# A change to a kernel

A Trainium2 kernel in raw Bass. Each change is traced through the code before it is run; then its result is given, and at the end why.

## The inputs

From the reference program:

~~~python
D_MODEL = 1024
BATCH = 1
SEQ = 512
DEPTH = 1
DEC_BATCH = 8
DEC_SEQ = 1
PAST_LEN = 4096
PAGE_SIZE = 128
N_META = 16
POOL_WIDTH = D_MODEL // 2
POOL_WINDOWS = (2, 4, 8, 16)
N_POOL_GROUPS = len(POOL_WINDOWS)
POOL_GROUP = POOL_WIDTH // N_POOL_GROUPS
POOL_STATE = max(POOL_WINDOWS) - 1
HEAD_DIM = 64
N_HEADS = (D_MODEL // 2) // HEAD_DIM
N_KV_HEADS = 2
GQA_GROUP = N_HEADS // N_KV_HEADS
ATTN_WIDTH = N_HEADS * HEAD_DIM
KV_WIDTH = N_KV_HEADS * HEAD_DIM
MIX_WIDTH = POOL_WIDTH + ATTN_WIDTH
IN_WIDTH = POOL_WIDTH + ATTN_WIDTH + 2 * KV_WIDTH
WINDOW = 128
BLOCK = 128
ROPE_DIM = HEAD_DIM // 4
ROPE_THETA = 500000.0
D_FF = ((8 * D_MODEL // 3 + 127) // 128) * 128
EPS = 1e-6
SCALE = HEAD_DIM ** -0.5
NEG_INF = -1e30
kernel_name = 'hymba_pool_swa_sink_macaron_step'
_drawn_inputs = setup_inputs
def setup_inputs(seed: int = 0) -> dict:
    key = jax.random.key(seed)
    ks = jax.random.split(key, 24)
    nrm = lambda k, shape, scale: scale * jax.random.normal(k, shape, jnp.float32)
    gain = lambda k, shape: 1.0 + 0.05 * jax.random.normal(k, shape, jnp.float32)
    n_win = min(WINDOW, PAST_LEN)
    return {
        'x_prompt': nrm(ks[0], (BATCH, SEQ, D_MODEL), 1.0),
        'x_sample': nrm(ks[1], (DEC_BATCH, DEC_SEQ, D_MODEL), 1.0),
        'state_pool': nrm(ks[2], (DEPTH, DEC_BATCH, POOL_STATE, POOL_WIDTH), 1.0),
        'cache_k': nrm(ks[3], (DEPTH, DEC_BATCH, n_win, N_KV_HEADS, HEAD_DIM), 1.0),
        'cache_v': nrm(ks[4], (DEPTH, DEC_BATCH, n_win, N_KV_HEADS, HEAD_DIM), 1.0),
        'meta_tokens': nrm(ks[5], (N_META, D_MODEL), 1.0),
        'ffn1_norm': gain(ks[6], (DEPTH, D_MODEL)),
        'ffn1_w_gate': nrm(ks[7], (DEPTH, D_MODEL, D_FF), D_MODEL ** -0.5),
        'ffn1_w_up': nrm(ks[8], (DEPTH, D_MODEL, D_FF), D_MODEL ** -0.5),
        'ffn1_w_down': nrm(ks[9], (DEPTH, D_FF, D_MODEL), D_FF ** -0.5),
        'mix_norm': gain(ks[10], (DEPTH, D_MODEL)),
        'w_in': nrm(ks[11], (DEPTH, D_MODEL, IN_WIDTH), D_MODEL ** -0.5),
        'q_norm': gain(ks[12], (DEPTH, HEAD_DIM)),
        'k_norm': gain(ks[13], (DEPTH, HEAD_DIM)),
        'attn_sinks': nrm(ks[14], (DEPTH, N_HEADS), 1.0),
        'pool_w': nrm(ks[15], (DEPTH, N_POOL_GROUPS, POOL_GROUP, POOL_GROUP), POOL_GROUP ** -0.5),
        'pool_scale': gain(ks[16], (DEPTH, POOL_WIDTH)),
        'w_out': nrm(ks[17], (DEPTH, MIX_WIDTH, D_MODEL), MIX_WIDTH ** -0.5),
        'ffn2_norm': gain(ks[18], (DEPTH, D_MODEL)),
        'ffn2_w_gate': nrm(ks[19], (DEPTH, D_MODEL, D_FF), D_MODEL ** -0.5),
        'ffn2_w_up': nrm(ks[20], (DEPTH, D_MODEL, D_FF), D_MODEL ** -0.5),
        'ffn2_w_down': nrm(ks[21], (DEPTH, D_FF, D_MODEL), D_FF ** -0.5),
    }
def setup_inputs(seed=0):
    import zlib
    import numpy as np
    out = dict(_drawn_inputs(seed))
    spreads = {}
    factors = {'q_norm': 8.0, 'attn_sinks': 8.0, 'ffn2_norm': 3.401}
    for name, (base, spread) in spreads.items():
        noise = np.random.default_rng([zlib.crc32(name.encode()), seed]).standard_normal(out[name].shape)
        drawn = base * np.exp(spread * noise) if base else spread * noise
        out[name] = __import__('jax').numpy.asarray(drawn.astype(out[name].dtype))
    for name, factor in factors.items():
        out[name] = (out[name] * factor).astype(out[name].dtype)
    return out
~~~

## The kernel

This version passes the check below. Parts that the changes do not touch are left out, as marked.

~~~python
import math
from contextlib import ExitStack
import numpy as np
import concourse.bass as bass
from concourse import mybir
ALU = mybir.AluOpType
ACT = mybir.ActivationFunctionType
F32 = mybir.dt.float32
F32R = mybir.dt.float32r
BF16 = mybir.dt.bfloat16
AX = mybir.AxisListType.X
P = 128
D = 1024
KD = D // P
F = 2816
KF = F // P
META, SEQ, NDEC = 16, 512, 8
TP = META + SEQ
NT = TP + NDEC
NH_ALL = NT // 2
NOUT = SEQ + NDEC
NH_OUT = NOUT // 2
HD = 64
HEADS, KVH = 8, 2
GQ = HEADS // KVH
WIN = 128
POOLW = 512
NG = 4
WINDOWS = (2, 4, 8, 16)
GROUPS = (3, 2, 1, 0)
STATE = 15
BLKS = 5
CUT = 3 * P
PAD = (-META) % P
NBLK = (PAD + TP) // P
QT = SEQ // P
PAST = 4096
ROPE = HD // 4
EPS = 1e-6
SCALE = HD ** -0.5
NEG = -1e30
LOWEST = -3e38
G_POOL, G_Q, G_K = 3 * KD, 3 * KD + NG, 3 * KD + NG + 1
N_GAIN = G_K + 1
C_SINK = N_GAIN
C_DSINK = C_SINK + HEADS
C_IDENT = C_DSINK + 1
N_FIXED = C_IDENT + P
RAW = 3
PLAIN = (4, 1)
PARTS = ((4, 7, 7), (7, 7, 7))
TILES = (8, 7, 7)
AT = (0, 8, 15)
KC = KD // 2
BLK = KC * P
IN_UNITS, OUT_UNITS = 10, KD
U_A1 = 0
U_B1 = U_A1 + 2 * PLAIN[0]
U_IN = U_B1 + 3 * KD
U_OUT = U_IN + IN_UNITS
U_A2 = U_OUT + OUT_UNITS
U_B2 = U_A2 + 2 * PLAIN[1]
U_END = U_B2 + 3 * KD
PROD = {"P1": (0, 0), "P7": (1, 5), "P6": (2, 6), "P2": (3, 2), "P5": (4, 4), "P3": (5, 3), "P4": (6, 1)}
FIRST_STEP = ("P1", "P7", "P6", "P2", "P5")
LATER_STEP = ("P1", "P7", "P3", "P6", "P4", "P2", "P5")
MIX = ["k", "v", "q0", "q1", "q2", "q3", "u0", "u1", "u2", "u3"]
PAIR_USES = ["k", "v", "q0", "q1", "q2", "q3", "u0", "u1", "P0", "u2", "P1", "u3", "P2", "P3"]
PAIR1 = {"v", "q1", "q3"}
NORM_AT = (1, 2, 6)
SQSUM_AT = (0, KD - 1, 2 * (KD - 1))
WARM = 5
PIECES = ((0, 2), (2, 4), (4, 8))
BEFORE_X = {0: ((0, 0),), 1: ((1, 0),), 2: ((0, 1), (1, 1)), 4: ((0, 2), (1, 2))}
ORDER = (0, 2, 4, 6, 1, 3, 5, 7)
def tiles_of(u):
    for b in (U_B1, U_B2):
        if b <= u < b + 3 * KD:
            return TILES[(u - b) // KD]
    return KD
def unit_no(s, p, i=0):
    return sum(PARTS[0]) * s + sum(PARTS[s][:p]) + i
def product_no(s, p, i, name):
    n, at = PARTS[s][p], 7 * unit_no(s, p)
    if name in ("P3", "P4"):
        if i == n - 1:
            return at + 7 * n - (name == "P3")
        return at + 5 + 7 * i + LATER_STEP.index(name) + 1
    if i == 0:
        return at + FIRST_STEP.index(name) + 1
    return at + 5 + 7 * (i - 1) + LATER_STEP.index(name) + 1
def uses_before(s, p, i):
    done = [(t, q, j) for t in range(2) for q in range(3) for j in range(PARTS[t][q]) if j % 3 == i % 3]
    return done.index((s, p, i))
def build(nc, a):
# ... lines 96 to 98 left out
    ARENA = (nc.sbuf_usable_end - base) // 32 * 32 - 32
    ctx.enter_context(nc.sbuf_tensor("arena", [P, ARENA // 4], F32))
    def place(name, shape, dt=F32, offset=None):
        size = int(np.prod(shape[1:])) * (2 if dt == BF16 else 4)
        size = (size + 31) // 32 * 32
        o = at[0] if offset is None else offset
        if offset is None:
            at[0] += size
            assert at[0] <= ARENA, (name, at[0])
        return nc.alloc_sbuf_tensor_at(name, list(shape), dt, offset=base + o), o + size
    xT, _ = place("xT", [P, KD, NT])
    xhi_at = at[0]
    xhi7, _ = place("xhi7", [P, KC, 7 * NH_ALL], F32R)
    xlo_at = at[0]
    xlo7, _ = place("xlo7", [P, KC, 7 * NH_ALL], F32R)
    xfull, _ = place("xfull", [P, KC, 7 * NH_ALL], offset=xlo_at)
# ... lines 115 to 117 left out
    hhi, _ = place("hhi", [P, TILES[0], NT], F32R)
    hlo, _ = place("hlo", [P, TILES[0], NT], F32R)
    h_end = at[0]
    w_at = at[0]
    full, raw_at = place("full", [P, 3, 7, BLK])
    raw_at = w_at + 7 * BLK * 4
    wlo7, _ = place("wlo7", [P, 3, 7, BLK], F32R, offset=w_at)
    whi7_at = at[0]
    whi7, _ = place("whi7", [P, 2, 7, BLK], F32R)
    w_end = at[0]
    raw, o = place("raw", [P, RAW, KD, P], offset=raw_at)
    whi, o = place("whi", [P, 2, KD, P], F32R, offset=o)
    wlo, o = place("wlo", [P, 2, KD, P], F32R, offset=o)
    assert o <= whi7_at
    rstd, _ = place("rstd", [P, NT])
    gate, _ = place("gate", [P, NT])
    act_gate, _ = place("act_gate", [P, NT])
    hid, _ = place("hid", [P, NT])
    upn_at = at[0]
    upn, _ = place("upn", [P, NT])
    p1c, _ = place("p1c", [P, NH_ALL])
    u2c, _ = place("u2c", [P, 2, NH_ALL])
    u4c, _ = place("u4c", [P, NH_ALL])
    t4, t4_end = place("t4", [P, KC, NH_ALL])
    prob, prob_end = place("prob", [P, 2, GQ, 2 * P], offset=upn_at)
    assert prob_end <= t4_end
    sq, _ = place("sq", [P, NT])
    sqsum, _ = place("sqsum", [P, NT])
    fixed, _ = place("fixed", [P, N_FIXED])
    ones, _ = place("ones", [P, 1])
    headsel, _ = place("headsel", [P, 2])
    nrm, _ = place("nrm", [P, 2, 2 * BLKS])
    qnrm, _ = place("qnrm", [P, 2, GQ * QT * KVH])
    dnrm, _ = place("dnrm", [HD, 2])
    eps64, _ = place("eps64", [P, 1])
    mask, _ = place("mask", [P, 2, 2 * P])
    eps, _ = place("eps", [P, 1])
    warm, _ = place("warm", [P, 1])
    dsum, _ = place("dsum", [P, NDEC])
    small, _ = place("small", [P, 2, 32])
    nsink, _ = place("nsink", [P, HEADS + 1])
    ngain, _ = place("ngain", [P, 3 * KD])
# ... lines 160 to 197 left out
    knrm, _ = place("knrm", [P, BLKS, P], offset=o)
# ... lines 199 to 205 left out
    ybuf, _ = place("ybuf", [P, 2, NOUT], offset=xhi_at)
    pooled_out = act_gate[:, 0:NOUT]
    ps = ctx.enter_context(nc.psum_tensor("ps", [P, 8, 512], F32))
# ... lines 209 to 213 left out
    def xbank(s, p, i):
        return 0 if (PARTS[s][p] - 1 - i) % 2 else 6
    def chain_bank(s, p, i, n):
        return ps[:, xbank(s, p, i), 0:n]
    def pair_bank(s, p, i, n):
        return ps[:, xbank(s, p, i) + 1, 0:n]
    def single_bank(n):
        return ps[:, 4, 0:n]
    def sem(name):
        return ctx.enter_context(nc.semaphore(name))
# ... lines 224 to 238 left out
    rstd_ready = sem("rstd_ready")
# ... lines 240 to 287 left out
    ohi_ready = sem("ohi_ready")
    olo_ready = sem("olo_ready")
    dnmax_ready = sem("dnmax_ready")
    dexp_ready = sem("dexp_ready")
    dprob_ready = sem("dprob_ready")
    dohi_ready = sem("dohi_ready")
    dolo_ready = sem("dolo_ready")
    y_sent = [sem("y_sent0"), sem("y_sent1")]
    mix_sent = sem("mix_sent")
    a_loaded = [sem(f"a_loaded{r}") for r in range(3)]
    b_loaded = [sem(f"b_loaded{r}") for r in range(3)]
    c_loaded = [sem(f"c_loaded{r}") for r in range(3)]
    added = sem("added")
    products = sem("products")
    s2_made = sem("s2_made")
    s4_made = sem("s4_made")
    hi_ready = [sem(f"hi_ready{r}") for r in range(3)]
    lo_ready = [sem(f"lo_ready{r}") for r in range(3)]
    p1_kept = sem("p1_kept")
    u2_kept = sem("u2_kept")
    u4_kept = sem("u4_kept")
    c11_summed = sem("c11_summed")
    gate0_scaled = sem("gate0_scaled")
    gate1_scaled = sem("gate1_scaled")
    up0_taken = sem("up0_taken")
    up1_taken = sem("up1_taken")
    silu0_ready = sem("silu0_ready")
    silu1_ready = sem("silu1_ready")
    hid_made = sem("hid_made")
    x_added = sem("x_added")
    ngain_made = sem("ngain_made")
    xe_ready = sem("xe_ready")
    t1_made = sem("t1_made")
    t2_made = sem("t2_made")
    t4_made = sem("t4_made")
    thi_ready = sem("thi_ready")
    tlo_ready = sem("tlo_ready")
    t4hi_ready = sem("t4hi_ready")
    t4lo_ready = sem("t4lo_ready")
    E_A1 = 0
    E_B1 = E_A1 + 2 * PLAIN[0]
    E_MIX = E_B1 + 3 * KD
    E_OUT = E_MIX + len(PAIR_USES)
# ... lines 331 to 334 left out
    E_USE = {u: E_MIX + i for i, u in enumerate(PAIR_USES)}
    before = {}
    for i, u in enumerate(PAIR_USES):
        prev = [v for v in PAIR_USES[:i] if pair_of[v] == pair_of[u]]
        before[u] = E_USE[prev[-1]] + 1 if prev else E_MIX - 1 + pair_of[u]
    filled = {u: i + 1 for i, u in enumerate(extra)}
    summed_at = {0: 4, 1: 7, 2: 9, 3: 10}
    STAGES = [dict(s=0, ua=U_A1, ub=U_B1, ea=E_A1, eb=E_B1, c0=0, n=NH_ALL),
              dict(s=1, ua=U_A2, ub=U_B2, ea=E_A2, eb=E_B2, c0=META, n=NH_OUT)]
    def whi_of(c):
        return {2: whi_u2, U_OUT + 2: whi3}.get(c, whi[:, c % 2, :, :])
    def wlo_of(c):
        return {2: wlo_u2, U_OUT + 2: wlo3}.get(c, wlo[:, c % 2, :, :])
    def blocks(n):
        return [(o, o // CUT, o % CUT) for o in (0, P, 2 * P, 3 * P)] + [(2 * n - P, 1, 2 * n - P - CUT)]
    def cut(n):
        return (0, 0, CUT), (1, CUT, 2 * n)
    def halves(tile2d, n):
        return tile2d.rearrange("p (s n) -> p s n", n=n)
    def gain(g, d):
        return gains[:, g * KD + d:g * KD + d + 1]
    def x_pair(t, d, n):
        return t[:, d // 2, (d % 2) * 2 * n:(d % 2 + 1) * 2 * n]
    def tokens(t, pr, slot, n, slots=1):
        return t[:, pr, slot * n:(slot + slots) * n]
    def head_of(i, k):
        return k // 2, 2 * (i // QT) + k % 2
    def two_by_two(v):
        return v.rearrange("p (g j) -> p g j", g=KVH)
    def step_sinks(v, i):
        return two_by_two(v)[:, :, 2 * (i // QT):2 * (i // QT) + 2]
    def qscale(i, k):
        g, j = head_of(i, k)
        c = (j * QT + i % QT) * KVH + g
        return qnrm[:, 1, c:c + 1]
    def squares(d):
        return (sq, hid)[d % 2] if d else sqsum
# ... lines 372 to 374 left out
        def load(c, src, at):
            if c >= RAW:
                sp.wait_ge(wlo_ready, c - RAW + 1)
            w = tiles_of(c) * P
            sp.dma_start(raw[:, c % RAW, 0:tiles_of(c), :].rearrange("p t c -> p (t c)"), src[:, at:at + w]
                         ).then_inc(raw_loaded[c % RAW], 16)
        def load_plain(s, u):
            load(STAGES[s]["ua"] + u, a[f"gu{s + 1}"], u * KD * P)
        def load_down(s, p, d):
            if d == 0:
                sp.wait_ge(products, product_no(s, p, PARTS[s][p] - 3, "P4"))
            load(STAGES[s]["ub"] + p * KD + d, a[f"d{s + 1}"], (AT[p] * KD + d * TILES[p]) * P)
# ... lines 387 to 399 left out
        def later_units(s, p, last):
            sp.wait_ge(wlo_ready, last + 1)
            sp.wait_ge(unit_done, last)
            load_unit(s, p, 1)
            sp.wait_ge(unit_done, last + 1)
            for i in range(2, PARTS[s][p]):
                load_unit(s, p, i)
        def downs(s, p):
            for d in range(KD):
                load_down(s, p, d)
                if d == 3 and p < 2:
                    load_unit(s, p + 1, 0)
        def load_piece(c, j):
            lo, hi = PIECES[j]
            sp.dma_start(raw[:, c, lo:hi, :].rearrange("p t c -> p (t c)"), a["gu1"][:, (c * KD + lo) * P:(c * KD + hi) * P]
                         ).then_inc(raw_loaded[c] if j == 2 else piece_loaded[c][j], 16)
# ... lines 416 to 432 left out
        def load_in(m):
            load(U_IN + m, a["w_in"], m * KD * P)
        def send_partner(x):
            c0, n = (0, NH_ALL) if x == 0 else (META, NH_OUT)
            sp.wait_ge(zg_ready, x + 1)
            sp.wait_ge(pads_zero, 5)
            half = ROPE // 2
            for h in range(0, P, HD):
                for to, src in ((h, h + half), (h + half, h)):
                    sp.dma_start(partner[to:to + half, x % 2, c0:c0 + 2 * n],
                                 zg[src:src + half, x % 2, c0:c0 + 2 * n]).then_inc(partner_there[x % 2], 16)
# ... lines 444 to 483 left out
    def _(pe):
# ... lines 485 to 498 left out
        def chunk(k):
            return (k % 2) * KC + k // 2
        def x_split(n):
            return lambda k, lo, h: x_pair(xlo7 if lo else xhi7, k, n)[:, h * n:(h + 1) * n]
        def columns(hi, lo_t, c0, n):
            return lambda k, lo, h: (lo_t if lo else hi)[:, k, c0 + h * n:c0 + (h + 1) * n]
        flat = nsum.rearrange("p s n -> p (s n)")
        def warm_up():
            pe.wait_ge(zeros_made, 1)
            for _ in range(WARM):
                nc.tensor.matmul(nsum[:, 0, 0:2 * P], hid[:, 0:P], hid[:, 0:2 * P], start=True, stop=True)
# ... lines 510 to 533 left out
        def norm_sums(i, c0, n):
            src = sqsum
            if i == 0:
                pe.wait_ge(sqx_summed, KD - 1)
                src = sqx[:, 0, :]
            else:
                pe.wait_ge(sqsum_ready, SQSUM_AT[i])
            for b, (o, _, _) in enumerate(blocks(n)):
                last = nc.tensor.matmul(nsum[:, 0, b:b + 1], src[:, c0 + o:c0 + o + P], ones[:, :], start=True, stop=True)
            last.then_inc(nsum_filled, 1)
        def norm_spread(i, c0, n, inv):
            pe.wait_ge(inv_ready, inv)
            for b, (_, h, o) in enumerate(blocks(n)):
                last = nc.tensor.transpose(nsum[:, h, o:o + P], nrm[:, 1, b:b + 1].to_broadcast([P, P]), ident[:, :])
            last.then_inc(spread, 1)
        def plain_products_1():
            n = NH_ALL
            def plain(c, dst, ks=None):
                product(c, dst, KD, x_split(n), n, None, ks, chunk)
# ... lines 553 to 561 left out
            for f in (2, 3):
                for j in range(2):
                    pe.wait_ge(evacuated, E_A1 + 2 * f + j - (3 if f == 2 else 1))
                    plain(2 * f + j, pair[j])
        def plain_products_2():
            n = NH_OUT
            def x_there(k):
                pe.wait_ge(xlo_ready, 2 * KD + k + 1)
            def plain(j, ks=None, wait_k=None):
                if ks is None or ks[0] == 0:
                    pe.wait_ge(evacuated, E_A2 + j - 1)
                product(U_A2 + j, outpair[j], KD, x_split(n), n, wait_k, ks, chunk)
            plain(0, None, x_there)
            norm_sums(2, META, n)
            plain(1, [0, 1])
            norm_spread(2, META, n, 6)
            plain(1, [2, 3, 4, 5, 6, 7])
            pe.wait_ge(rstd_ready, 3)
        def unit_product(s, p, i, name):
            n = STAGES[s]["n"]
            block, slot = PROD[name]
            dst = (chain_bank(s, p, i, n) if name in ("P1", "P6", "P5", "P3") else
                   pair_bank(s, p, i, n) if name in ("P7", "P4") else single_bank(n))
            first = name in ("P1", "P7", "P2")
            for pr in range(KC):
                cols = slice(pr * P, (pr + 1) * P)
                whi_t, wlo_t = whi7[:, i % 2, block, cols], wlo7[:, i % 3, block, cols]
                xhi_t, xlo_t = tokens(xhi7, pr, slot, n), tokens(xlo7, pr, slot, n)
                nc.tensor.matmul(dst, whi_t, xhi_t, start=(first and pr == 0), stop=False, skip_group_check=True)
                nc.tensor.matmul(dst, whi_t, xlo_t, start=False, stop=False, skip_group_check=True)
                last = nc.tensor.matmul(dst, wlo_t, xhi_t, start=False, stop=(pr == KC - 1), skip_group_check=True)
            last.then_inc(products, 1)
        def p1(s, p, i):
            u = unit_no(s, p, i)
            pe.wait_ge(lo_ready[0], u + 1)
            if i >= 2:
                pe.wait_ge(gate1_scaled, u - 1)
                pe.wait_ge(up0_taken, u - 1)
            elif i == 1:
                pe.wait_ge(evacuated, STAGES[s]["eb"] + KD * p)
            elif p == 0 and s == 0:
                pe.wait_ge(evacuated, E_B1 - 1)
            unit_product(s, p, i, "P1")
        def p7(s, p, i):
            if i == 0:
                pe.wait_ge(tlo_ready, KC * (s + 1))
            unit_product(s, p, i, "P7")
        def p6(s, p, i):
            u = unit_no(s, p, i)
            pe.wait_ge(lo_ready[1], u + 1)
            pe.wait_ge(p1_kept, u + 1)
            unit_product(s, p, i, "P6")
        def p2(s, p, i):
            u = unit_no(s, p, i)
            if u:
                pe.wait_ge(c11_summed, u)
            unit_product(s, p, i, "P2")
        def p5(s, p, i):
            u = unit_no(s, p, i)
            pe.wait_ge(lo_ready[2], u + 1)
            pe.wait_ge(u2_kept, u + 1)
            unit_product(s, p, i, "P5")
        def p3(s, p, i):
            pe.wait_ge(u4_kept, unit_no(s, p, i) + 1)
            unit_product(s, p, i, "P3")
        def p4(s, p, i):
            pe.wait_ge(up1_taken, unit_no(s, p, i) + 1)
            if i == 0:
                pe.wait_ge(t4lo_ready, s + 1)
            unit_product(s, p, i, "P4")
        def last_down():
            n, c, t = NH_OUT, U_END - 1, TILES[2]
            x = columns(hhi, hlo, META, n)
            pe.wait_ge(wlo_ready, c + 1)
            pe.wait_ge(evacuated, E_B2 + 3 * KD - 2)
            for h in range(2):
                for k in range(t):
                    for w, lo in ((whi, 0), (whi, 1), (wlo, 0)):
                        last = nc.tensor.matmul(pair[1][:, h, 0:n], w[:, c % 2, k, :], x(k, lo, h),
                                                start=(k == 0 and w is whi and not lo),
                                                stop=(k == t - 1 and w is wlo))
                last.then_inc(unit_done if h else half_done, 1)
# ... lines 644 to 652 left out
            def h_there(k):
                if d == 0 and k in (0, t - 2, t - 1):
                    pe.wait_ge(hlo_ready, tf + (t - 2 if k == 0 else k + 1))
# ... lines 656 to 682 left out
        def project(m, ks=None, wait_k=None):
            name = MIX[m]
            if ks is None or ks[0] == 0:
                pe.wait_ge(evacuated, before[name])
            q = name[0] == "q"
            n = NH_OUT if q else NH_ALL
            product(U_IN + m, pair[pair_of[name]], KD, columns(xhi, xlo, META if q else 0, n), n, wait_k, ks)
        def k_sums():
            pe.wait_ge(zg_ready, 1)
            pe.wait_ge(rstd_ready, 2)
            for b, (o, _, _) in enumerate(blocks(NH_ALL)):
                last = nc.tensor.matmul(nsum[:, 0, 2 * b:2 * b + 2], zsq[:, 0, o:o + P], headsel[:, :],
                                        start=True, stop=True)
            last.then_inc(nsum_filled, 1)
        def k_spread():
            pe.wait_ge(inv_ready, 3)
            for b, (_, h, o) in enumerate(blocks(NH_ALL)):
                src = knrm[:, b, :]
                last = nc.tensor.transpose(nsum[:, h, o:o + P], src, ident[:, :])
            last.then_inc(spread, 1)
# ... lines 703 to 718 left out
        def x_there(k):
            pe.wait_ge(xlo_ready, KD + k + 1)
# ... lines 721 to 745 left out
        def use(name):
            pe.wait_ge(evacuated, before[name])
            return pair[pair_of[name]]
        def pool_map(g):
            dst = use(f"P{g}")
            pe.wait_ge(pooled, g + 1)
            for s in range(2):
                last = nc.tensor.matmul(dst[:, s, 0:NH_OUT], poolw[:, GROUPS[g], :], gate[:, s * NH_OUT:(s + 1) * NH_OUT],
                                        start=True, stop=True)
            last.then_inc(pair_filled, 1)
# ... lines 756 to 781 left out
        def turn_probs(i):
            pe.wait_ge(prob_ready, i + 1)
            for b in range(2):
                for j in range(GQ):
                    last = nc.tensor.transpose(banks_of[i % 3][:, b, j * P:(j + 1) * P], prob[:, i % 2, j, b * P:(b + 1) * P],
                                               ident[:, :])
            last.then_inc(probs_turned, 1)
        def attend(i):
            t = i % QT
            pe.wait_ge(probT_ready, i + 1)
            for b in range(2):
                for g in range(KVH):
                    last = nc.tensor.matmul(banks_of[i % 3][g * HD:(g + 1) * HD, 0, 0:2 * P],
                                            tok[:, (t + b) * P + g * HD:(t + b) * P + (g + 1) * HD],
                                            probT[:, b, g * 2 * P:(g + 1) * 2 * P], start=(b == 0), stop=(b == 1))
                    if b:
                        last.then_inc(attended, 1)
        def decode_scores(part):
            if part == 0:
                pe.wait_ge(newk_placed, 1)
                pe.wait_ge(dq_ready, KVH)
                pe.wait_ge(probT_ready, 2)
            for b in range(part * NDEC // 2, (part + 1) * NDEC // 2):
                last = nc.tensor.matmul(turn[:, 1, b * HEADS:(b + 1) * HEADS], ckT[:, b, :], dq[:, b, :, :],
                                        start=True, stop=True)
            if part:
                last.then_inc(dscores_filled, 1)
        def decode_turn():
            pe.wait_ge(dscores_kept, 1)
            nc.tensor.transpose(turn[0:HD, 1, 0:P], dscoreT[:, :], ident[:, :]).then_inc(dscores_filled, 1)
        def decode_turn_back():
            pe.wait_ge(dprob_ready, 1)
            pe.wait_ge(probT_ready, 4)
            nc.tensor.transpose(nsum[:, 1, 0:HD], dprob[:, :], ident[0:HD, 0:HD]).then_inc(dprobs_filled, 1)
        def decode_attend(part):
            if part == 0:
                pe.wait_ge(newv_placed, 16 * NDEC)
                pe.wait_ge(dprobs_kept, 1)
                pe.wait_ge(probT_ready, 5)
            by_row = dprobT[:, :].rearrange("p (g b j) -> p g b j", g=KVH, b=NDEC)
            for b in range(part * NDEC // 2, (part + 1) * NDEC // 2):
                last = nc.tensor.matmul(turn[:, 1, b * HEADS:(b + 1) * HEADS], cv[:, b, :], by_row[:, :, b, :],
                                        start=True, stop=True)
            if part:
                last.then_inc(douts_filled, 1)
# ... lines 827 to 835 left out
            def mixed_there(k):
                if d < 2 and k < NG:
                    pe.wait_ge(plo_ready, GROUPS.index(k) + 1)
                elif d < 2 and k < NG + 2:
                    pe.wait_ge(dolo_ready, 1)
                elif d < 2:
                    pe.wait_ge(olo_ready, 2 * QT)
# ... lines 843 to 907 left out
    def _(act):
        act.dma_start(fixed[:, 0:N_GAIN], a["fixed"][:, 0:N_GAIN]).then_inc(gains_loaded, 16)
        act.dma_start(fixed[:, N_GAIN:N_FIXED], a["fixed"][:, N_GAIN:N_FIXED]).then_inc(fixed_loaded, 16)
        def late_consts():
            act.dma_start(mask[:], a["masks"]).then_inc(masks_loaded, 16)
        def split_hi(c):
            t = tiles_of(c)
            act.wait_ge(raw_loaded[c % RAW], 16 * (c // RAW + 1))
            if c == U_OUT + 2:
                act.wait_ge(sin_ready, 5)
                act.wait_ge(rot_ready, 5)
                act.wait_ge(nsum_filled, 5)
            elif c > 2:
                act.wait_ge(unit_done, c - 1)
            nc.scalar.copy(whi_of(c)[:, 0:t, :], raw[:, c % RAW, 0:t, :]).then_inc(whi_ready, 1)
        def split_down(s, p, d):
            if d < 2:
                act.wait_ge(products, product_no(s, p, PARTS[s][p] - 2, "P4"))
            split_hi(STAGES[s]["ub"] + KD * p + d)
        def x_hi(dst, d, g, c0, n):
            nc.scalar.activation(dst, xT[:, d, c0:c0 + 2 * n], ACT.Copy, scale=gain(g, d)).then_inc(xhi_ready, 1)
        def x_even(pr, g, c0, n):
            nc.scalar.activation(t4[:, pr, 0:n], xT[:, 2 * pr, c0 + n:c0 + 2 * n], ACT.Copy, scale=gain(g, 2 * pr)
                                 ).then_inc(xe_ready, 1)
        def t_hi(s, pr, n):
            act.wait_ge(t4_made, KC * s + pr + 1)
            nc.scalar.copy(tokens(xhi7, pr, 4, n, 3), tokens(xfull, pr, 4, n, 3)).then_inc(thi_ready, 1)
        def t4_hi(s, n):
            act.wait_ge(unit_done, STAGES[s]["ua"] + 2 * PLAIN[s])
            nc.scalar.copy(xhi7[:, :, n:2 * n], t4[:, :, 0:n]).then_inc(t4hi_ready, 1)
        def root(dst, src, mean, i):
            act.wait_ge(nsum_filled, i)
            return nc.scalar.activation(dst, src, ACT.Sqrt, scale=1.0 / mean, bias=eps[0:dst.shape[0], 0:1])
        def norm_root(i):
            root(nrm[:, 0, 0:BLKS], nsum[:, 0, 0:BLKS], D, NORM_AT[i]).then_inc(root_ready, 1)
        def norm_keep(i, c0, n):
            act.wait_ge(spread, i + 1 + (i == 2))
            for h, left, right in cut(n):
                last = nc.scalar.copy(rstd[:, c0 + left:c0 + right], nsum[:, h, 0:right - left])
            last.then_inc(rstd_ready, 1)
        def square(i, d, c0, n):
            if d > 2:
                act.wait_ge(sqsum_ready, SQSUM_AT[i - 1] + d - 2)
            nc.scalar.activation(squares(d)[:, c0:c0 + 2 * n], xT[:, d, c0:c0 + 2 * n], ACT.Square
                                 ).then_inc(sq_ready, 1)
        def hi_a(s, p, i):
            k = 16 * (uses_before(s, p, i) + 1)
            act.wait_ge(a_loaded[i % 3], k)
            act.wait_ge(added, unit_no(s, p, i) + 1)
            if i >= 2:
                act.wait_ge(products, product_no(s, p, i - 2, "P7"))
            elif unit_no(s, p):
                act.wait_ge(products, 7 * unit_no(s, p))
            nc.scalar.copy(whi7[:, i % 2, 0:2, :], full[:, i % 3, 0:2, :]).then_inc(hi_ready[0], 1)
        def hi_b(s, p, i):
            act.wait_ge(s2_made, unit_no(s, p, i) + 1)
            if i >= 2:
                act.wait_ge(products, product_no(s, p, i - 2, "P2"))
            nc.scalar.copy(whi7[:, i % 2, 2:4, :], full[:, i % 3, 2:4, :]).then_inc(hi_ready[1], 1)
        def hi_c(s, p, i):
            act.wait_ge(s4_made, unit_no(s, p, i) + 1)
            if i >= 2:
                act.wait_ge(products, product_no(s, p, i - 2, "P4"))
            nc.scalar.copy(whi7[:, i % 2, 4:7, :], full[:, i % 3, 4:7, :]).then_inc(hi_ready[2], 1)
        def keep_p1(s, p, i):
            u, n = unit_no(s, p, i), STAGES[s]["n"]
            act.wait_ge(products, product_no(s, p, i, "P1"))
            if u:
                act.wait_ge(c11_summed, u)
            nc.scalar.copy(p1c[:, 0:n], chain_bank(s, p, i, n)).then_inc(p1_kept, 1)
        def keep_u2(s, p, i):
            u, n = unit_no(s, p, i), STAGES[s]["n"]
            act.wait_ge(products, product_no(s, p, i, "P6"))
            if u > 1:
                act.wait_ge(up0_taken, u - 1)
            nc.scalar.copy(u2c[:, u % 2, 0:n], chain_bank(s, p, i, n)).then_inc(u2_kept, 1)
        def keep_u4(s, p, i):
            u, n = unit_no(s, p, i), STAGES[s]["n"]
            act.wait_ge(products, product_no(s, p, i, "P5"))
            if u:
                act.wait_ge(up1_taken, u)
            nc.scalar.copy(u4c[:, 0:n], chain_bank(s, p, i, n)).then_inc(u4_kept, 1)
        def silu_0(s, p, i):
            u, n, c0 = unit_no(s, p, i), STAGES[s]["n"], STAGES[s]["c0"]
            act.wait_ge(gate0_scaled, u + 1)
            if i:
                act.wait_ge(hid_made, u)
            nc.scalar.activation(act_gate[:, c0:c0 + n], gate[:, c0:c0 + n], ACT.Silu).then_inc(silu0_ready, 1)
        def silu_1(s, p, i):
            u, n, c0 = unit_no(s, p, i), STAGES[s]["n"], STAGES[s]["c0"]
            act.wait_ge(gate1_scaled, u + 1)
            if i:
                act.wait_ge(hid_made, u)
            nc.scalar.activation(act_gate[:, c0 + n:c0 + 2 * n], gate[:, c0 + n:c0 + 2 * n], ACT.Silu
                                 ).then_inc(silu1_ready, 1)
        def hid_hi(s, p, i):
            n, c0 = STAGES[s]["n"], STAGES[s]["c0"]
            act.wait_ge(hid_made, unit_no(s, p, i) + 1)
            t = i + (PLAIN[s] if p == 0 else 0)
            nc.scalar.copy(hhi[:, t, c0:c0 + 2 * n], hid[:, c0:c0 + 2 * n]).then_inc(hhi_ready, 1)
        def plain_silu(s, f):
            n, c0 = STAGES[s]["n"], STAGES[s]["c0"]
            act.wait_ge(evacuated, STAGES[s]["ea"] + 2 * f + 1)
            nc.scalar.activation(act_gate[:, c0:c0 + 2 * n], gate[:, c0:c0 + 2 * n], ACT.Silu).then_inc(silu_ready, 1)
        def plain_hid_hi(s, f):
            n, c0 = STAGES[s]["n"], STAGES[s]["c0"]
            act.wait_ge(evacuated, STAGES[s]["ea"] + 2 * f + 2)
            nc.scalar.copy(hhi[:, f, c0:c0 + 2 * n], hid[:, c0:c0 + 2 * n]).then_inc(hhi_ready, 1)
        def part(s, p):
            n = PARTS[s][p]
            if s + p:
                act.wait_ge(unit_done, STAGES[s]["ub"] + KD * p)
            for i in range(n):
                if i:
                    keep_u4(s, p, i - 1)
                    hi_c(s, p, i)
                keep_p1(s, p, i)
                if i + 1 < n:
                    hi_a(s, p, i + 1)
                if i:
                    silu_1(s, p, i - 1)
                keep_u2(s, p, i)
                if i == 0 and p == 0:
                    t4_hi(s, STAGES[s]["n"])
                if i + 1 < n:
                    hi_b(s, p, i + 1)
                else:
                    split_down(s, p, 0)
                if i:
                    hid_hi(s, p, i - 1)
                silu_0(s, p, i)
            keep_u4(s, p, n - 1)
            silu_1(s, p, n - 1)
            split_down(s, p, 1)
            hid_hi(s, p, n - 1)
# ... lines 1043 to 1067 left out
        act.wait_ge(consts_made, 2)
        nc.scalar.copy(warm[:, :], eps[:, :]).then_inc(warmed, 1)
        def piece_hi(c, j):
            lo, hi = PIECES[j]
            act.wait_ge(raw_loaded[c] if j == 2 else piece_loaded[c][j], 16)
            nc.scalar.copy(whi[:, c, lo:hi, :], raw[:, c, lo:hi, :]).then_inc(whi_ready if j == 2 else first_hi, 1)
        for t, k in enumerate(ORDER):
            for c, j in BEFORE_X.get(t, ()):
# ... lines 1076 to 1115 left out
        def split_next(m):
            split_hi(U_IN + m + 2)
# ... lines 1118 to 1133 left out
        def exps(i):
            act.wait_ge(nmax_ready, i + 1)
            s = i % 2
            for j in range(GQ):
                sc = banks_of[i % 3][:, j // 2, (j % 2) * 2 * P:(j % 2 + 1) * 2 * P]
                nc.scalar.activation(sc, sc, ACT.Exp, bias=small[:, s, 4 + j:5 + j],
                                     accum_out=small[:, s, 12 + j:13 + j])
            nc.scalar.activation(small[:, s, 16:20], small[:, s, 8:12], ACT.Exp).then_inc(exp_ready, 1)
        def out_probT(i):
            act.wait_ge(probs_turned, i + 1)
            if i >= 1:
                act.wait_ge(attended, KVH * i)
            nc.scalar.copy(probT[:, :, :], banks_of[i % 3][:, :, :]).then_inc(probT_ready, 1)
        def out_hi(i):
            t, c = i % QT, NG + 2 * (i // QT)
            act.wait_ge(attended, KVH * (i + 1))
            nc.scalar.copy(mhi[:, c:c + 2, t * P:(t + 1) * P],
                           banks_of[i % 3][:, 0, 0:2 * P].rearrange("p (j q) -> p j q", j=2)).then_inc(ohi_ready, 1)
        def pool_hi(g):
            act.wait_ge(evacuated, E_USE[f"P{g}"] + 1)
            nc.scalar.copy(mhi[:, GROUPS[g], :], pooled_out[:, :]).then_inc(phi_ready, 1)
        split_next(0)
        spread_z(0)
# ... lines 1157 to 1162 left out
        def q_root(r):
            cols = slice(r * QT * KVH * 2, (r + 1) * QT * KVH * 2)
            act.wait_ge(nsum_filled, 4 + r)
            return nc.scalar.activation(qnrm[:, 0, cols], nsum[:, r, cols], ACT.Sqrt, scale=1.0, bias=eps64[:, 0:1])
# ... lines 1167 to 1241 left out
    def _(dve):
        steps = [0]
        def chain(ins):
            steps[0] += 1
            ins.then_inc(step, 1)
            dve.wait_ge(step, steps[0])
# ... lines 1248 to 1254 left out
        def split_lo(c):
            t = tiles_of(c)
            dve.wait_ge(whi_ready, c + 1)
            nc.vector.tensor_tensor(wlo_of(c)[:, 0:t, :], raw[:, c % RAW, 0:t, :],
                                    whi_of(c)[:, 0:t, :].bitcast(F32), ALU.subtract).then_inc(wlo_ready, 1)
        def x_lo(lo, hi, t, d, g, c0, n):
            dve.wait_ge(xhi_ready, g * KD + t + 1)
            nc.vector.scalar_tensor_tensor(out=lo, in0=xT[:, d, c0:c0 + 2 * n], scalar=gain(g, d),
                                           in1=hi.bitcast(F32), op0=ALU.mult, op1=ALU.subtract
                                           ).then_inc(xlo_ready, 1)
        def add_square(i, d, c0, n):
            cols, done = slice(c0, c0 + 2 * n), SQSUM_AT[i - 1] + d
            dve.wait_ge(sq_ready, KD * (i - 1) + d + 1)
            if d > 1:
                dve.wait_ge(sqsum_ready, done - 1)
            nc.vector.tensor_tensor(sqsum[:, cols], sqsum[:, cols], squares(d)[:, cols], ALU.add
                                    ).then_inc(sqsum_ready, 1)
        def t_sums(s, pr, g, c0, n):
# ... lines 1273 to 1275 left out
            nc.vector.scalar_tensor_tensor(out=tokens(xfull, pr, 4, n), in0=xT[:, e, left], scalar=gain(g, e),
                                           in1=t4[:, pr, 0:n], op0=ALU.mult, op1=ALU.subtract).then_inc(t1_made, 1)
            nc.vector.scalar_tensor_tensor(out=tokens(xfull, pr, 5, n), in0=xT[:, o, right], scalar=gain(g, o),
                                           in1=t4[:, pr, 0:n], op0=ALU.mult, op1=ALU.subtract)
# ... lines 1280 to 1288 left out
        def t_lo(s, pr, n):
            dve.wait_ge(thi_ready, KC * s + pr + 1)
            nc.vector.tensor_tensor(tokens(xlo7, pr, 4, n, 3), tokens(xfull, pr, 4, n, 3),
                                    tokens(xhi7, pr, 4, n, 3).bitcast(F32), ALU.subtract).then_inc(tlo_ready, 1)
        def t4_lo(s, n):
            dve.wait_ge(t4hi_ready, s + 1)
            nc.vector.tensor_tensor(xlo7[:, :, n:2 * n], t4[:, :, 0:n], xhi7[:, :, n:2 * n].bitcast(F32),
                                    ALU.subtract).then_inc(t4lo_ready, 1)
        def weight_sums(s, p, i):
# ... lines 1298 to 1303 left out
            dve.wait_ge(added, u + 1)
            nc.vector.tensor_tensor(full[:, r, 2, :], full[:, r, 1, :], full[:, r, 6, :], ALU.add
                                    ).then_inc(s2_made, 1)
            dve.wait_ge(s2_made, u + 1)
            nc.vector.tensor_tensor(full[:, r, 5, :], full[:, r, 2, :], full[:, r, 3, :], ALU.add
                                    ).then_inc(s4_made, 1)
        def weight_lo(s, p, i, g):
            b = (slice(0, 2), slice(2, 4), slice(4, 7))[g]
            dve.wait_ge(hi_ready[g], unit_no(s, p, i) + 1)
            if g == 1:
                dve.wait_ge(s4_made, unit_no(s, p, i) + 1)
            nc.vector.tensor_tensor(wlo7[:, i % 3, b, :], full[:, i % 3, b, :], whi7[:, i % 2, b, :].bitcast(F32),
                                    ALU.subtract).then_inc(lo_ready[g], 1)
        def take_up1(s, p, i):
            u, n, c0 = unit_no(s, p, i), STAGES[s]["n"], STAGES[s]["c0"]
            dve.wait_ge(u4_kept, u + 1)
            nc.vector.tensor_tensor(upn[:, c0 + n:c0 + 2 * n], pair_bank(s, p, i, n), u4c[:, 0:n], ALU.add
                                    ).then_inc(up1_taken, 1)
        def take_up0(s, p, i):
            u, n, c0 = unit_no(s, p, i), STAGES[s]["n"], STAGES[s]["c0"]
            dve.wait_ge(products, product_no(s, p, i, "P4"))
            nc.vector.tensor_tensor(upn[:, c0:c0 + n], pair_bank(s, p, i, n), u2c[:, u % 2, 0:n], ALU.add
                                    ).then_inc(up0_taken, 1)
        def scale_gate1(s, p, i):
            u, n, c0 = unit_no(s, p, i), STAGES[s]["n"], STAGES[s]["c0"]
            cols = slice(c0 + n, c0 + 2 * n)
            dve.wait_ge(products, product_no(s, p, i, "P3"))
            if i:
                dve.wait_ge(silu1_ready, u)
            nc.vector.tensor_tensor(gate[:, cols], chain_bank(s, p, i, n), rstd[:, cols], ALU.mult
                                    ).then_inc(gate1_scaled, 1)
        def scale_gate0(s, p, i):
            u, n, c0 = unit_no(s, p, i), STAGES[s]["n"], STAGES[s]["c0"]
            cols = slice(c0, c0 + n)
            dve.wait_ge(products, product_no(s, p, i, "P2"))
            dve.wait_ge(p1_kept, u + 1)
            if i:
                dve.wait_ge(silu0_ready, u)
            elif 3 * s + p:
                dve.wait_ge(x_added, KD * (3 * s + p))
            nc.vector.tensor_tensor(gate[:, cols], single_bank(n), p1c[:, 0:n], ALU.add).then_inc(c11_summed, 1)
            dve.wait_ge(c11_summed, u + 1)
            nc.vector.tensor_tensor(gate[:, cols], gate[:, cols], rstd[:, cols], ALU.mult).then_inc(gate0_scaled, 1)
        def make_hid(s, p, i):
            u, n, c0 = unit_no(s, p, i), STAGES[s]["n"], STAGES[s]["c0"]
            cols = slice(c0, c0 + 2 * n)
            dve.wait_ge(silu0_ready, u + 1)
            dve.wait_ge(silu1_ready, u + 1)
            dve.wait_ge(up1_taken, u + 1)
            dve.wait_ge(up0_taken, u + 1)
            nc.vector.tensor_tensor(hid[:, cols], upn[:, cols], act_gate[:, cols], ALU.mult).then_inc(hid_made, 1)
        def hid_lo(s, f, t):
            n, c0 = STAGES[s]["n"], STAGES[s]["c0"]
            cols = slice(c0, c0 + 2 * n)
            dve.wait_ge(hhi_ready, KF * s + f + 1)
            nc.vector.tensor_tensor(hlo[:, t, cols], hid[:, cols], hhi[:, t, cols].bitcast(F32), ALU.subtract
                                    ).then_inc(hlo_ready, 1)
        def unit_hid_lo(s, p, i):
            t = i + (PLAIN[s] if p == 0 else 0)
            hid_lo(s, AT[p] + t, t)
        def plain_gate(s, f, banks):
            n, c0 = STAGES[s]["n"], STAGES[s]["c0"]
            cols = slice(c0, c0 + 2 * n)
            dve.wait_ge(unit_done, STAGES[s]["ua"] + 2 * f + 1)
            nc.vector.tensor_tensor(halves(gate[:, cols], n), banks[:, :, 0:n], halves(rstd[:, cols], n), ALU.mult
                                    ).then_inc(evacuated, 1)
        def plain_hid(s, f, banks):
            n, c0 = STAGES[s]["n"], STAGES[s]["c0"]
            cols = slice(c0, c0 + 2 * n)
            dve.wait_ge(unit_done, STAGES[s]["ua"] + 2 * f + 2)
            dve.wait_ge(silu_ready, PLAIN[0] * s + f + 1)
            nc.vector.scalar_tensor_tensor(out=halves(hid[:, cols], n), in0=banks[:, :, 0:n], scalar=-1.0,
                                           in1=halves(act_gate[:, cols], n), op0=ALU.mult, op1=ALU.mult
                                           ).then_inc(evacuated, 1)
        def invert(i, dst, src):
            dve.wait_ge(root_ready, i)
            nc.vector.reciprocal(dst, src).then_inc(inv_ready, 1)
        def down(s, p, d):
# ... lines 1382 to 1398 left out
            else:
                dst = x_d
            nc.vector.tensor_tensor(dst, gate[:, cols], x_d, ALU.add).then_inc(x_added, 1)
        def last_down():
            e, n = E_B2 + 3 * KD - 1, NH_OUT
            for h in range(2):
# ... lines 1405 to 1410 left out
                nc.vector.scalar_tensor_tensor(out=gate[:, cols], in0=pair[1][:, h, 0:n], scalar=-0.5,
                                               in1=rstd[:, cols], op0=ALU.mult, op1=ALU.mult).then_inc(evacuated, 1)
                dve.wait_ge(evacuated, e + 1 + h)
                if h == 0:
# ... lines 1415 to 1459 left out
        def piece_lo(c, j):
            lo, hi = PIECES[j]
            dve.wait_ge(whi_ready if j == 2 else first_hi, c + 1 if j == 2 else 2 * j + c + 1)
            nc.vector.tensor_tensor(wlo[:, c, lo:hi, :], raw[:, c, lo:hi, :], whi[:, c, lo:hi, :].bitcast(F32),
                                    ALU.subtract).then_inc(wlo_ready if j == 2 else first_lo, 1)
# ... lines 1465 to 1471 left out
        nc.vector.tensor_scalar(nsink[:, :], fixed[:, C_SINK:C_IDENT], -1.0, None, ALU.mult)
        nc.vector.tensor_scalar(ngain[:, :], gains[:, 0:3 * KD], -1.0, None, ALU.mult).then_inc(ngain_made, 1)
        for k in range(1, KD):
            dve.wait_ge(sqx_ready, k + 1)
            if k > 1:
                dve.wait_ge(sqx_summed, k - 1)
            nc.vector.tensor_tensor(sqx[:, 0, :], sqx[:, 0, :], sqx[:, k, :], ALU.add).then_inc(sqx_summed, 1)
            if k == 1:
                split_lo(2)
# ... lines 1481 to 1517 left out
        def split_next(m):
            split_lo(U_IN + m + 2)
        def scaled(m, dst, c0, n):
            dve.wait_ge(unit_done, U_IN + m + 1)
            nc.vector.tensor_tensor(halves(dst, n), pair[pair_of[MIX[m]]][:, :, 0:n],
                                    halves(rstd[:, c0:c0 + 2 * n], n), ALU.mult).then_inc(evacuated, 1)
        def take_z(x):
            c0, n = (0, NH_ALL) if x == 0 else (META, NH_OUT)
            dve.wait_ge(zg_ready, x) if x else None
            scaled(x + (x > 0), gate[:, c0:c0 + 2 * n], c0, n)
# ... lines 1528 to 1558 left out
        def pool_out(g):
            dve.wait_ge(pair_filled, filled[f"P{g}"])
            if g:
                dve.wait_ge(plo_ready, g)
            nc.vector.tensor_scalar(halves(pooled_out[:, :], NH_OUT), pair[0][:, :, 0:NH_OUT],
                                    gains[:, G_POOL + GROUPS[g]:G_POOL + GROUPS[g] + 1], None, ALU.mult).then_inc(evacuated, 1)
        def take_u(g):
            if g >= 2:
                dve.wait_ge(pair_filled, filled[f"P{g - 2}"])
                dve.wait_ge(summed, summed_at[g - 2])
            scaled(6 + g, up[:, g % 2, 16:16 + NT], 0, NH_ALL)
        def maxima(i):
# ... lines 1571 to 1582 left out
            nc.vector.tensor_tensor(two_by_two(small[:, s, 8:12]), two_by_two(small[:, s, 4:8]), step_sinks(sink, i),
                                    ALU.add).then_inc(nmax_ready, 1)
        def normalise(i):
            s = i % 2
            dve.wait_ge(exp_ready, i + 1)
            chain(nc.vector.tensor_tensor(small[:, s, 20:24], small[:, s, 12:16], small[:, s, 16:20], ALU.add))
            chain(nc.vector.reciprocal(small[:, s, 24:28], small[:, s, 20:24]))
            if i >= 2:
                dve.wait_ge(probs_turned, i - 1)
            inverse = small[:, s, 24:28].rearrange("p (j o) -> p j o", o=1).to_broadcast([P, GQ, 2 * P])
            nc.vector.tensor_tensor(prob[:, s, :, :], banks_of[i % 3].rearrange("p s (j k) -> p (s j) k", k=2 * P),
                                    inverse, ALU.mult).then_inc(prob_ready, 1)
        def out_lo(i):
            t, c = i % QT, NG + 2 * (i // QT)
            dve.wait_ge(ohi_ready, i + 1)
            nc.vector.tensor_tensor(mlo[:, c:c + 2, t * P:(t + 1) * P],
                                    banks_of[i % 3][:, 0, 0:2 * P].rearrange("p (j q) -> p j q", j=2),
                                    mhi[:, c:c + 2, t * P:(t + 1) * P].bitcast(F32), ALU.subtract
                                    ).then_inc(olo_ready, 1)
# ... lines 1602 to 1661 left out
        chain(nc.vector.scalar_tensor_tensor(out=dsmall[:, 1:2], in0=dsmall[:, 7:8], scalar=-1.0,
                                             in1=ndsink, op0=ALU.mult, op1=ALU.min))
        nc.vector.tensor_tensor(dsmall[:, 2:3], dsmall[:, 1:2], dsink, ALU.add).then_inc(dnmax_ready, 1)
        normalise(3)
        maxima(4)
# ... lines 1667 to 1669 left out
        chain(nc.vector.reciprocal(dsmall[:, 6:7], dsmall[:, 5:6]))
        nc.vector.tensor_scalar(dprob[:, :], dprob[:, :], dsmall[:, 6:7], None, ALU.mult).then_inc(dprob_ready, 1)
        dve.wait_ge(zg_ready, 5)
        pool_mean(0)
# ... lines 1674 to 1708 left out
        for d in range(KD):
            dve.wait_ge(unit_done, U_OUT + d + 1)
            x_d = halves(xT[:, d, META:NT], NH_OUT)
            nc.vector.tensor_tensor(x_d, outpair[d % 2][:, :, 0:NH_OUT], x_d, ALU.add).then_inc(evacuated, 1)
            if d:
                split_lo(U_OUT + d + 2)
# ... lines 1715 to 1735 left out
    def _(pool):
# ... lines 1737 to 1743 left out
        def window_sums(g):
            pool.wait_ge(evacuated, E_USE[f"u{g}"] + 1)
            if g:
                pool.wait_ge(pooled, g)
            src, steps = up[:, g % 2, :], GROUPS[g]
            for s in range(steps + 1):
                dst = wsum[:, (g + steps - s) % 2, :]
                nc.gpsimd.tensor_tensor(dst[:, 16:16 + TP], src[:, 16:16 + TP],
                                        src[:, 16 - (1 << s):16 + TP - (1 << s)], ALU.add).then_inc(summed, 1)
                pool.wait_ge(summed, summed_at[g] - steps + s)
                src = dst
        pool.wait_ge(pads_zero, 4)
        pool.wait_ge(mixin_loaded, 16 * 6)
        for x in range(5):
# ... lines 1758 to 1765 left out
            dst = hid[:, :] if x == 0 else qT[:, x - 1, :]
            nc.gpsimd.tensor_tensor(dst, hid[:, cols], sq[:, cols], ALU.add).then_inc(rot_ready, 1)
            pool.wait_ge(rot_ready, x + 1)
        pool.wait_ge(pads_zero, 6)
# ... lines 1770 to 1774 left out
        def pool_lo(g):
            pool.wait_ge(phi_ready, g + 1)
            nc.gpsimd.tensor_tensor(mlo[:, GROUPS[g], :], pooled_out[:, :], mhi[:, GROUPS[g], :].bitcast(F32), ALU.subtract
                                    ).then_inc(plo_ready, 1)
# ... lines 1779 to 1805 left out
def kernel(**inputs):
# ... lines 1807 to 1812 left out
    def units(w, rows, cols):
        return w.reshape(cols, rows, P, -1, P).transpose(2, 3, 0, 1, 4)
# ... lines 1815 to 1847 left out
    a = {n: nc.dram_tensor(n, v.shape, f32, kind="ExternalInput").ap() for n, v in given.items()}
    a |= {n: nc.dram_tensor(n, v, f32, kind="ExternalOutput").ap() for n, v in outs.items()}
# ... lines 1850 to 1860 left out
~~~

## The check

Each version is built for the chip and then run in the instruction-level simulator with its race detector on. The run must end, and the outputs must be finite and agree with the reference within bounds. A version can fail by a data race, a semaphore race, a deadlock, NaN or inf, wrong values, a read of memory that it has not written, or a refusal by the build. The simulator fills memory that was never written with NaN and refuses most reads of bytes that still belong to an earlier tile.

## Change 1, to the kernel above

~~~diff
--- before.py
+++ after.py
@@ -135,7 +135,6 @@
     hid, _ = place("hid", [P, NT])
     upn_at = at[0]
     upn, _ = place("upn", [P, NT])
-    p1c, _ = place("p1c", [P, NH_ALL])
     u2c, _ = place("u2c", [P, 2, NH_ALL])
     u4c, _ = place("u4c", [P, NH_ALL])
     t4, t4_end = place("t4", [P, KC, NH_ALL])
@@ -303,10 +302,9 @@
     s4_made = sem("s4_made")
     hi_ready = [sem(f"hi_ready{r}") for r in range(3)]
     lo_ready = [sem(f"lo_ready{r}") for r in range(3)]
-    p1_kept = sem("p1_kept")
+    p1_seeded = sem("p1_seeded")
     u2_kept = sem("u2_kept")
     u4_kept = sem("u4_kept")
-    c11_summed = sem("c11_summed")
     gate0_scaled = sem("gate0_scaled")
     gate1_scaled = sem("gate1_scaled")
     up0_taken = sem("up0_taken")
@@ -577,12 +575,13 @@
             norm_spread(2, META, n, 6)
             plain(1, [2, 3, 4, 5, 6, 7])
             pe.wait_ge(rstd_ready, 3)
+            nc.tensor.matmul(single_bank(n), whi[:, 0, 0, :], tokens(xhi7, 0, 0, n), start=True, stop=True)
         def unit_product(s, p, i, name):
             n = STAGES[s]["n"]
             block, slot = PROD[name]
             dst = (chain_bank(s, p, i, n) if name in ("P1", "P6", "P5", "P3") else
                    pair_bank(s, p, i, n) if name in ("P7", "P4") else single_bank(n))
-            first = name in ("P1", "P7", "P2")
+            first = name in ("P1", "P7")
             for pr in range(KC):
                 cols = slice(pr * P, (pr + 1) * P)
                 whi_t, wlo_t = whi7[:, i % 2, block, cols], wlo7[:, i % 3, block, cols]
@@ -609,12 +608,10 @@
         def p6(s, p, i):
             u = unit_no(s, p, i)
             pe.wait_ge(lo_ready[1], u + 1)
-            pe.wait_ge(p1_kept, u + 1)
+            pe.wait_ge(p1_seeded, u + 1)
             unit_product(s, p, i, "P6")
         def p2(s, p, i):
-            u = unit_no(s, p, i)
-            if u:
-                pe.wait_ge(c11_summed, u)
+            pe.wait_ge(p1_seeded, unit_no(s, p, i) + 1)
             unit_product(s, p, i, "P2")
         def p5(s, p, i):
             u = unit_no(s, p, i)
@@ -969,12 +966,12 @@
             if i >= 2:
                 act.wait_ge(products, product_no(s, p, i - 2, "P4"))
             nc.scalar.copy(whi7[:, i % 2, 4:7, :], full[:, i % 3, 4:7, :]).then_inc(hi_ready[2], 1)
-        def keep_p1(s, p, i):
+        def seed_p1(s, p, i):
             u, n = unit_no(s, p, i), STAGES[s]["n"]
             act.wait_ge(products, product_no(s, p, i, "P1"))
             if u:
-                act.wait_ge(c11_summed, u)
-            nc.scalar.copy(p1c[:, 0:n], chain_bank(s, p, i, n)).then_inc(p1_kept, 1)
+                act.wait_ge(gate0_scaled, u)
+            nc.scalar.copy(single_bank(n), chain_bank(s, p, i, n)).then_inc(p1_seeded, 1)
         def keep_u2(s, p, i):
             u, n = unit_no(s, p, i), STAGES[s]["n"]
             act.wait_ge(products, product_no(s, p, i, "P6"))
@@ -1021,7 +1018,7 @@
                 if i:
                     keep_u4(s, p, i - 1)
                     hi_c(s, p, i)
-                keep_p1(s, p, i)
+                seed_p1(s, p, i)
                 if i + 1 < n:
                     hi_a(s, p, i + 1)
                 if i:
@@ -1336,14 +1333,11 @@
             u, n, c0 = unit_no(s, p, i), STAGES[s]["n"], STAGES[s]["c0"]
             cols = slice(c0, c0 + n)
             dve.wait_ge(products, product_no(s, p, i, "P2"))
-            dve.wait_ge(p1_kept, u + 1)
             if i:
                 dve.wait_ge(silu0_ready, u)
             elif 3 * s + p:
                 dve.wait_ge(x_added, KD * (3 * s + p))
-            nc.vector.tensor_tensor(gate[:, cols], single_bank(n), p1c[:, 0:n], ALU.add).then_inc(c11_summed, 1)
-            dve.wait_ge(c11_summed, u + 1)
-            nc.vector.tensor_tensor(gate[:, cols], gate[:, cols], rstd[:, cols], ALU.mult).then_inc(gate0_scaled, 1)
+            nc.vector.tensor_tensor(gate[:, cols], single_bank(n), rstd[:, cols], ALU.mult).then_inc(gate0_scaled, 1)
         def make_hid(s, p, i):
             u, n, c0 = unit_no(s, p, i), STAGES[s]["n"], STAGES[s]["c0"]
             cols = slice(c0, c0 + 2 * n)
~~~

### Trace

1. The diff, hunk by hunk:
- The SBUF tensor `p1c` goes, so everything placed after `upn` moves down.
- The semaphores `p1_kept` and `c11_summed` go; `p1_seeded` comes.
- `plain_products_2` gains a matmul into `single_bank(n)` (bank 4) that reads `whi[:, 0, 0, :]` and `xhi7` slot 0.
- `first` loses `"P2"`, so P2 accumulates in bank 4.
- `p6` and `p2` wait on `p1_seeded`.
- `seed_p1` on ScalarE copies the chain bank (0 or 6) into bank 4.
- `part` calls `seed_p1`.
- `scale_gate0` becomes one multiply of bank 4 by `rstd` and has no `p1_kept` wait.

2. Space and overlays. `prob` starts at `upn_at` and needs 2*4*256*4 = 8192 bytes. From there to `t4_end` lie `upn` 2144, `u2c` 2144, `u4c` 1088 and `t4` 4288, in all 9664 bytes. The assert `prob_end <= t4_end` holds, and the arena shrinks by 1088 bytes.

3. Does the seed hit bank 4 while another engine uses it? For unit u, `seed_p1` waits for P1 of u and `gate0_scaled` >= u. P2 of u-1 is complete by then, since `scale_gate0` waited for it, and VectorE's read is complete too. For u = 0 there is no gate wait; P1 itself waits for `evacuated` >= 7. For u = 1 the wait is 1, for u = 18 it is 18, for u = 38 it is 38. P2 of u waits `p1_seeded` >= u+1, and P7, between P1 and P2, writes bank 1 or 7. Bank 4 alternates cleanly among ScalarE, TensorE and VectorE.

4. Does the chain bank stay intact until ScalarE has read it? `p6` waits `p1_seeded` >= u+1 before it writes the same bank. It still accumulates on P1 with `start=False`. Closed by that wait. In `scale_gate0`, the removed `p1_kept` wait guarded only `p1c`; P2 completion now implies the seed. The write of `gate[:, cols]` keeps its `silu0_ready` or `x_added` wait. One write replaces two, and `silu_0` waits for `gate0_scaled`. Closed.

5. Does P2 add to the seed or overwrite it? The Trainium skill's PSUM page says that ScalarE writes leave `has_written` alone, and a matmul without `first_mm` adds only where the bit is set. So bank 4, columns 0:n, must have bits set by TensorE.
For stage 1 (s = 1), n = 260. The added matmul has `start=True` and writes exactly 260 columns, so those bits are set. P2 never clears them, and seeding does not either.
For stage 0, n = 268. The last writer of bank 4 before unit 0 lies in left-out lines (209 to 213 and the middle of `plain_products_1`). The waits 1 and 2 for f = 2 imply that the first four plain products use four bank pairs, so a 268-column product in bank 4 is plausible. This part is not decided.

6. Operands of the added matmul. `whi` is F32R and `xhi7` is F32R; `single_bank(n)` is F32 with 260 columns, inside one bank. Legal. Its write to bank 4 comes after `pe.wait_ge(rstd_ready, 3)`. The seed of u = 18 waits for its P1, later on TensorE, and matmuls complete in program order. Bank side closed.

7. Who owns the bytes of `whi[:, 0, 0, :]` at that moment? Offsets relative to `w_at`: one slot of `full` is 7*512*4 = 14336 bytes, so slot 1 is 14336 to 28672 and slot 2 is 28672 to 43008. `raw_at` = 14336. `raw` takes 3*8*128*4 = 12288, ending at 26624. `whi` takes 8192: `whi[:, 0]` is 26624 to 30720 and `whi[:, 1]` is 30720 to 34816. So `whi[:, 0, 0, :]` is 26624 to 27136. Block 6 of slot 1 begins at 14336 + 6*2048 = 26624. The added read is exactly on the first 512 bytes of `full[:, 1, 6, :]`.

8. When is slot 1 filled for part (1, 0)? U_A2 = 8 + 24 + 10 + 8 = 50. The plain units are 50 (`whi[:, 0]`) and 51 (`whi[:, 1]`). `later_units` does:
`sp.wait_ge(wlo_ready, last + 1)`, `sp.wait_ge(unit_done, last)`, `load_unit(s, p, 1)`, then `sp.wait_ge(unit_done, last + 1)` before units 2 on.
The call is left out, but with last = 51 the scheme matches the overlay: slot 1 crosses only `whi[:, 0]`, free once unit 50 is done (`unit_done` >= 51). Slot 2 crosses `whi[:, 1]`, free at `unit_done` >= 52. The wait on `wlo_ready` >= 52 frees `raw`. That wait is met without TensorE passing the added instruction, because VectorE splits unit 51 before its product.

9. Is anything else between the load and the added read? TensorE order is `plain(0)`, which raises `unit_done` to 51; `norm_sums`; `plain(1, ...)`, which raises it to 52; the `rstd_ready` wait; the added matmul. The DMA may be issued after `unit_done` 51, so it overlaps `plain(1, ...)`, and it does not wait for the added matmul. TensorE in turn waits for no load before it. `load_unit` itself is left out. Even were last + 1 the governing count, `unit_done` 52 is also raised before the added matmul.

10. Is block 6 of slot 1 really written? `weight_sums` has `full[:, r, 2, :] = full[:, r, 1, :] + full[:, r, 6, :]`, with blocks 2 and 5 made there. P4 reads block 6, so it is filled for i = 1 by a load or by a sum that follows that load. The read of `whi[:, 0, 0, :]` and that write have no ordering wait either way.

11. Could the dummy value do harm numerically? The seed overwrites its result, so only the bits matter; the values are harmless. The access pair is still unordered, and the race detector runs.

12. `whi[:, 0]` is also rewritten by `split_down(1, 0, 0)` for unit 52, but that waits on a later P4 product, after the added matmul. Closed. `xhi7` slot 0 is only read from here until later stages. Closed.

13. Weighing. The bank 4 protocol holds, and the bits in stage 0 are plausible but unseen. The added matmul reads bytes whose ownership passed to the `full` slot 1 load when unit 50 finished. The forecast is that the race detector reports that SBUF read against the fill of slot 1. Wrong values through clear bits in stage 0 are the lesser possibility.

Verdict before the run: it fails with a data race (chance of passing: 14 in 100).

### Result

The version failed with a data race.

~~~text
RaceCondition: Single-core race (core 0)
READ(whi_61) without proper synchronization with prior op WRITE(full_57) that updates b_loaded1 to 96, but this READ only waited on b_loaded1 >= 80. The prior op is SDMA packets on HWDGE queue of SP (qSPDynamicHW) engines 0,1,2,3,4,5,6,7,8,9,10,11,12,13,14,15 (#163 on engine 0).
Prior Instruction I-391 :  SP DMACopy out=[dt.float32@full_57_set+6656:[[10752, 128], [1, 512]]] in=[dt.float32@gu2_set+5632:[[45056, 128], [1, 512]]] queue=qSPDynamicHW mode=Copy oob_is_err=True cce_op=AluOpType.bypass single_packet=False ant_dge_precooked=True  update:S[b_loaded1]+=16
Current Instruction I-5085 :  PE Matmult wait:S[rstd_ready]>=3 out=[dt.float32@ps_set+2048:[[4096, 128], [1, 260]]] in=[dt.float32r@xhi7_50_set:[[7504, 128], [1, 260]], dt.float32r@whi_61_set:[[2048, 128], [1, 128]]] start_tensor_calc=True stop_tensor_calc=True tile_size=(128, 128) tile_position=(0, 0) 
~~~

## Trying a fix

Step 7 found this. The added `Matmult` I-5085 reads `whi_61`; I-391 writes 512 floats per partition at `full_57` element 6656, byte 26624. That load raises `b_loaded1` to 96, while TensorE had waited for 80. The repair must read a `whi` slot still held by an unfinished plain unit.

~~~diff
--- before.py
+++ after.py
@@ -573,8 +573,8 @@
             norm_sums(2, META, n)
             plain(1, [0, 1])
+            nc.tensor.matmul(single_bank(n), whi[:, 1, 0, :], tokens(xhi7, 0, 0, n), start=True, stop=True)
             norm_spread(2, META, n, 6)
             plain(1, [2, 3, 4, 5, 6, 7])
             pe.wait_ge(rstd_ready, 3)
-            nc.tensor.matmul(single_bank(n), whi[:, 0, 0, :], tokens(xhi7, 0, 0, n), start=True, stop=True)
         def unit_product(s, p, i, name):
             n = STAGES[s]["n"]
~~~

Unit 51 still owns `whi[:, 1]`, bytes 30720 to 34816, beyond slot 1. The dummy precedes the last product behind `unit_done` 52, which likely gates the slot 2 load. It still sets 260 columns' bits at its new place, unless a later `start=True` write to bank 4 clears them before P2. The new risk is `outpair[1]` including bank 4: its open sum would then be broken. The stage 0 bits and earlier bank 4 readers also rest on left-out lines. The printed protocol makes a separate bank likely, so a pass is favoured. Chance of passing: 80 in 100.

The patched version failed with a data race.

~~~text
PsumBankConflict: PSUM bank conflict (core 0): Activation READ(ps) and the earlier PE WRITE(ps) both use PSUM bank 4, partitions 0-31, and nothing orders them: the earlier instruction is PE instruction #4095 and engine Activation is only synchronized with PE instructions through #4082. Two engines may not access one 2048-byte PSUM bank within the same 32-partition quadrant at the same time, reads included and whether or not their bytes overlap (here partitions 0-127 on PE and 0-127 on Activation): the bank is one single-ported RAM per partition and the hardware does not arbitrate. On trn2 the NEFF runs to completion and NRT reports TRAINIUM_NC_ERROR_TYPE_PSUM_COLLISION (NRT_EXEC_COMPLETED_WITH_ERR, code 1004), a colliding read can return corrupted data and a colliding Activation or DVE write is mostly dropped; measured for every pairing of a PE write, an Activation read or write and a DVE read or write in one block, clean across quadrants and across banks. Order the two with a semaphore wait, or put them on different banks. (neuron-cc's scheduler fences such pairs, in a pass concours
~~~

### A second try, on top of the first

The run shows that the first fault is gone but its patch fell short: the new place was wrong. TensorE instruction 4095 follows 4082 by 13, which is 12 matmuls of `plain(1, [0, 1])` and the dummy. ScalarE knows TensorE through 4082, likely the end of `norm_sums(2, META, n)`, so `norm_root(2)` likely reads `nsum` in bank 4 while the dummy writes it. `rstd_ready` 3 shows that ScalarE has finished with `nsum`, and `unit_done` 52 then no longer protects `whi`. The message is cut after these facts. The dummy therefore belongs after that wait and needs operands no load overwrites. `ident` stays constant, and `rstd` is placed alone, made ready by that very wait, and float32 like `ident`. Moving part of `plain(1)` would instead rest on the unseen `product`.

~~~diff
--- before.py
+++ after.py
@@ -573,8 +573,8 @@
             norm_sums(2, META, n)
             plain(1, [0, 1])
-            nc.tensor.matmul(single_bank(n), whi[:, 1, 0, :], tokens(xhi7, 0, 0, n), start=True, stop=True)
             norm_spread(2, META, n, 6)
             plain(1, [2, 3, 4, 5, 6, 7])
             pe.wait_ge(rstd_ready, 3)
+            nc.tensor.matmul(single_bank(n), ident[:, :], rstd[:, META:META + n], start=True, stop=True)
         def unit_product(s, p, i, name):
             n = STAGES[s]["n"]
~~~

`rstd_ready` 3 orders the dummy after ScalarE's last `nsum` copy and makes `rstd` readable; neither operand overlaps a weight slot. It sets the same 260 columns in all quadrants before P2, and the seed waits for the later P1. Stage 0 should have its bits: plain products 2 and 3 must use the two pairs outside `pair`, hence bank 4 after the first norm. What remains is an unseen user of bank 4 or simulator treatment of the ScalarE seed. Chance of passing: 88 in 100.

The patched version passed the check.

The run confirms an added matmul that is ordered and still sets the bits; the patched version was not run on a chip. It cures the fault and gives up no printed overlap or part of the change.

Try 1's "The repair must read a `whi` slot" is false: the passing matmul reads none. Its free bank 4 was a guess at left-out lines, and the second message shows that ScalarE still read that bank. Try 2's "must use the two pairs outside `pair`" is a guess at left-out lines too.

## Why change 1 failed

The rule that decides the first fault comes from the message: a read must be ordered with another agent's write to the same bytes. Before the change nothing printed read `whi[:, 0]` between the product of unit 50 and the load, so `unit_done` 51 was enough to give the slot away.

The first try brought in a second fault, by the bank rule that its message states: two engines may not access one PSUM bank in one quadrant unordered. The change itself kept that rule, because its matmul stood after the `rstd_ready` wait. That the reader is `norm_root(2)` is inferred, since the lines that place `nsum` are left out.

A chip would likely be unharmed by the first fault (not run): the added matmul only reads these bytes, and `seed_p1` overwrites its product in bank 4 before P2 adds. The Trainium skill's PSUM page says matmul writes set the bits, and ScalarE writes leave them.

The trace in hindsight. The forecast was right, and by the real cause; steps 7 to 9 decided it, and they hold.

Step 5 left the bits of bank 4 in stage 0 open, and step 13 kept this as a second possible fault. The patched version has the same seeding and passes, so the check finds no fault there; the chip's bits in stage 0 stay not run. Steps 8 and 9 rested on the left-out `load_unit`, and on last = 51; the message confirms that nothing ordered the load with the read.

The trace did not ask who used bank 4 earlier in `plain_products_2`. At the change's own place the `rstd_ready` wait named in step 6 covered that use; a repair that moves the matmul has to ask it.

To carry over. When a dummy matmul is added only to set `has_written` bits, compute the byte range of each operand against the overlays placed on it, and check that every write to those bytes by a DMA or another engine is ordered with the read, even though its values are thrown away. Before moving it, check who still uses its PSUM bank at the new place.
